# A change to a kernel

A Trainium2 kernel in Tile. Each change is traced through the code before it is run; then its result is given, and at the end why.

## The inputs

From the reference program:

~~~python
D_MODEL = 2048
BATCH = 1
SEQ = 256
DEPTH = 1
CHUNK = 64
Q_BLOCK = 128
N_MEM = 256
EPS = 1e-6
D_FF = 5504
MLA_HEADS = 8
QK_NOPE = 128
QK_ROPE = 64
V_HEAD = 128
Q_LORA = 512
KV_LORA = 256
ROPE_THETA = 10000.0
RWKV_HEADS = 16
RWKV_HEAD = 64
RWKV_WIDTH = RWKV_HEADS * RWKV_HEAD
DECAY_LORA = 64
A_LORA = 64
GATE_LORA = 128
LNX_EPS = 64e-5
MEM_HEADS = 4
MEM_HEAD = 256
N_BRANCH = 2
MLA_COLS = Q_LORA + KV_LORA + QK_ROPE
RWKV_COLS = 3 * RWKV_WIDTH + DECAY_LORA + A_LORA + GATE_LORA
GATE_COLS = N_BRANCH * D_MODEL
IN_COLS = MLA_COLS + RWKV_COLS + GATE_COLS
kernel_name = 'hybrid_mla_rwkv7_gated_macaron_layer'
~~~

The reference program's inputs, by name, type and shape:

~~~text
x: float32 [1, 256, 2048]
mem: float32 [1, 256, 2048]
positions: int32 [1, 256]
n_ffn1_pre: float32 [1, 2048]
n_ffn1_post: float32 [1, 2048]
w_ffn1_gate: float32 [1, 2048, 5504]
w_ffn1_up: float32 [1, 2048, 5504]
w_ffn1_down: float32 [1, 5504, 2048]
n_mix_pre: float32 [1, 2048]
n_mix_post: float32 [1, 2048]
w_in: float32 [1, 2048, 8256]
b_gate: float32 [1, 4096]
n_q_lat: float32 [1, 512]
w_uq: float32 [1, 512, 1536]
n_kv_lat: float32 [1, 256]
w_ukv: float32 [1, 256, 2048]
w_oa: float32 [1, 1024, 2048]
mu_shift: float32 [1, 3328]
w0: float32 [1, 1024]
w_w2: float32 [1, 64, 1024]
a0: float32 [1, 1024]
w_a2: float32 [1, 64, 1024]
w_g2: float32 [1, 128, 1024]
k_k: float32 [1, 1024]
k_a: float32 [1, 1024]
r_k: float32 [1, 16, 64]
lnx_w: float32 [1, 1024]
lnx_b: float32 [1, 1024]
w_ob: float32 [1, 1024, 2048]
w_o: float32 [1, 2048, 2048]
n_x_pre: float32 [1, 2048]
n_x_post: float32 [1, 2048]
n_mem: float32 [1, 2048]
w_cq: float32 [1, 2048, 1024]
w_ckv: float32 [1, 2048, 2048]
w_co: float32 [1, 1024, 2048]
n_ffn2_pre: float32 [1, 2048]
n_ffn2_post: float32 [1, 2048]
w_ffn2_gate: float32 [1, 2048, 5504]
w_ffn2_up: float32 [1, 2048, 5504]
w_ffn2_down: float32 [1, 5504, 2048]
~~~

## The kernel

This version passes the check below. Parts that the changes do not touch are left out, as marked.

~~~python
import math
from contextlib import ExitStack, contextmanager
import numpy as np
import concourse.bass as bass
import concourse.tile as tile
from concourse import mybir
from concourse.masks import make_identity
from concourse._compat import with_exitstack
F32 = mybir.dt.float32
F32R = mybir.dt.float32r
I32 = mybir.dt.int32
AF = mybir.ActivationFunctionType
ALU = mybir.AluOpType
AX = mybir.AxisListType
PSUM = bass.MemoryType.PSUM
P = 128
D = 2048
T = 256
NT = T // P
KD = D // P
DFF = 5504
KF = DFF // P
EPS = 1e-6
# ... lines 24 to 44 left out
NC = T // CHUNK
GP = 4
HEADS_G = 2 * GP
PAIRS = 2 * GP
LNX_EPS = 64e-5
# ... lines 50 to 65 left out
class Layer:
    def __init__(self, ctx, tc, a):
# ... lines 68 to 75 left out
        self.stat = mk("stat", 4)
# ... lines 77 to 79 left out
        self.psm = mk("psm", 4, space=PSUM)
# ... lines 81 to 88 left out
        self.mhalf = self.const.tile([P, 1], F32, tag="mhalf", name="mhalf")
        nc.gpsimd.memset(self.mhalf, -0.5)
        self.pad(self.const, 128)
        warm = self.const.tile([P, 1], F32, tag="warm", name="warm")
        nc.scalar.activation(out=warm, in_=self.mhalf, func=AF.Copy, scale=self.mhalf)
# ... lines 94 to 99 left out
        self.X = self.hpool.tile([P, NT, D], F32, tag="big", name="X")
# ... lines 101 to 105 left out
    def c(self, name, rows=P):
        o = 0
        for n, w in CST.items():
            if n == name:
                return self.cst[:rows, o : o + w]
            o += w
    @contextmanager
    def priority(self, base):
        keep = self.tc.cur_priority
        self.tc.cur_priority = base
        yield
        self.tc.cur_priority = keep
    @contextmanager
    def hot(self):
        keep = self.tc.cur_priority
        self.tc.cur_priority = self.hot_next
        yield
        self.hot_next = self.tc.cur_priority
        self.tc.cur_priority = keep
    @contextmanager
    def ahead(self, n):
        self.tc.cur_priority -= n
        yield
        self.tc.cur_priority += n
    def weave(self, hot, first, fill, second):
        at = {0: first, 1: second}
        def run(i, g):
            with self.priority(at[i]):
                v = next(g, None)
                at[i] = self.tc.cur_priority
            return v
        with self.tc.manual_schedule(engines={mybir.EngineType.PE}):
            owed = 0.0
            while (want := run(0, hot)) is not None:
                while (not want()) if callable(want) else owed < want:
# ... lines 141 to 147 left out
    def after(self, ins, prev):
        same = ins.ins.engine == prev.ins.engine
        kind = mybir.DependencyClass.NoSync if same else mybir.DependencyClass.Sync
        self.tc.add_manual_dep(
            ins.ins, prev.ins.name, mybir.DependencyInfo(kind, mybir.DependencyReason.DATA), reason="order")
    def weights(self, w, nk, c0, n, feed=None, still=False):
        nc = self.nc
        kt = WT // n
        for k in range(0, nk, kt):
# ... lines 157 to 164 left out
            for j in range(0, m, step):
# ... lines 166 to 169 left out
                with self.ahead(self.lead):
                    cast = nc.scalar.copy(out=hi[:, e], in_=raw[:, e])
                    self.last_split = nc.vector.tensor_sub(
                        out=lo[:, e], in0=raw[:, e], in1=hi[:, e].bitcast(F32))
                if self.hold:
                    for ins, prev in zip((cast, self.last_split), self.hold.pop(0)):
                        if prev is not None:
                            self.after(ins, prev)
                for i in range(j, j + step):
                    yield k + i, hi[:, i * n : (i + 1) * n], lo[:, i * n : (i + 1) * n]
# ... lines 180 to 182 left out
    def lin_ch_steps(self, w, nk, c0, n, x, evac, feed=None):
        nc = self.nc
        nt = n // P
        ps = [self.psm.tile([P, 2, T], F32, tag="mm", name="mm") for _ in range(nt)]
        for k, hi, lo in self.weights(w, nk, c0, n, feed, True):
# ... lines 188 to 195 left out
            yield k
# ... lines 197 to 201 left out
    def lin_tok(self, *args):
        for _ in self.lin_tok_steps(*args):
            pass
    def lin_tok_steps(self, w, nk, c0, n, xh, xl, evac, skew=0):
        nc = self.nc
        ps = [self.psm.tile([P, n], F32, tag="mm", name="mm") for _ in range(NT)]
        def part(x, t, k):
            return x[t][:, k, :] if isinstance(x, list) else x[:, k, t * P : (t + 1) * P]
        def step(t, k, hi, lo):
            nc.tensor.matmul(ps[t], part(xh, t, k), hi, start=(k == 0), stop=False)
            nc.tensor.matmul(ps[t], part(xh, t, k), lo, start=False, stop=False)
            self.last_mm = nc.tensor.matmul(ps[t], part(xl, t, k), hi, start=False, stop=(k == nk - 1))
        held = []
        for k, hi, lo in self.weights(w, nk, c0, n):
            if k >= nk - skew:
                held.append((k, hi, lo))
                continue
            for t in range(NT):
                step(t, k, hi, lo)
                yield k
        for t in range(NT):
            for h in held:
                step(t, *h)
            if skew:
                evac(t, ps[t])
        if not skew:
            for t in range(NT):
                evac(t, ps[t])
    def rstd(self, ss, n, half=False):
# ... lines 231 to 233 left out
        tot = self.stat.tile([P, 1], F32, tag="tot", name="tot")
        r = self.stat.tile([P, 1], F32, tag="rstd", name="rstd", bufs=8)
        add = f * EPS
        if m > 1:
            nc.vector.tensor_reduce(out=tot, in_=ss[:, : m - 1], axis=AX.X, op=ALU.add)
            nc.vector.tensor_scalar(out=tot, in0=tot, scalar1=f / n, scalar2=add, op0=ALU.mult, op1=ALU.add)
            add = tot
        nc.vector.tensor_scalar(
            out=r, in0=ss[:, m - 1 : m], scalar1=f / n, scalar2=add, op0=ALU.mult, op1=ALU.add)
        nc.gpsimd.tensor_tensor(out=r, in0=r, in1=self.mhalf, op=ALU.pow)
        return r
    def row(self, r):
        nc = self.nc
        ps = self.pss.tile([P, T], F32, tag="sm", name="rB")
        for t in range(NT):
            nc.tensor.matmul(
                ps[:, t * P : (t + 1) * P], r[t].broadcast_to([P, P]), self.ident, start=True, stop=True)
        out = self.stat.tile([P, T], F32, tag="row", name="row", bufs=2)
        nc.scalar.copy(out=out, in_=ps)
        return out
    def lazy_row(self, r):
        made = []
        def get():
            if not made:
                made.append(self.row(r() if callable(r) else r))
            return made[0]
        return get
    def sumsq(self, src, acc):
        n = src.shape[-1]
        junk = self.tmp.tile([P, 512], F32, tag="junk", name="junk")
        return self.nc.scalar.activation(out=junk[:, :n], in_=src, func=AF.Square, accum_out=acc)
    def split(self, src, hi, lo, g=None):
# ... lines 266 to 268 left out
        return (
            nc.scalar.activation(out=hi, in_=src, func=AF.Copy, scale=g),
            nc.vector.scalar_tensor_tensor(
                out=lo, in0=src, scalar=g, in1=hi.bitcast(F32), op0=ALU.mult, op1=ALU.subtract))
    def transposed(self, src, hi, lo, gain, t, k0):
        nc = self.nc
        m = src.shape[-1] // P
        pt = self.pst.tile([P, m, P], F32, tag="tr", name="tr")
        for j in range(m):
            nc.tensor.transpose(pt[:, j, :], src[:, j * P : (j + 1) * P], self.ident)
        s = slice(t * P, (t + 1) * P)
        if isinstance(hi, list):
            self.split(pt, hi[t][:, k0 : k0 + m, :], lo[t][:, k0 : k0 + m, :])
            return
        if gain is None:
            self.split(pt, hi[:, k0 : k0 + m, s], lo[:, k0 : k0 + m, s])
            return
        for j in range(m):
            self.split(pt[:, j, :], hi[:, k0 + j, s], lo[:, k0 + j, s], self.col(gain, k0 + j))
    def pre_norm(self, gain, update, spill=None, hold=False):
        nc = self.nc
        h = self.hpool.tile([P, KD, 2, T], F32R, tag="hT", name="hT", bufs=1)
        hi, lo = h[:, :, 0, :], h[:, :, 1, :]
        ss = [self.stat.tile([P, 4], F32, tag="ss", name="ss") for _ in range(NT)]
        done = []
        for c in range(4):
            s = slice(c * 512, (c + 1) * 512)
            pts = [self.pst.tile([P, 2, T], F32, tag="tr", name="tr") for _ in range(2)]
            for t in range(NT):
                new = update(t, s)
                if hold and c + t > 2:
                    self.after(new, done[c + t - 3][1])
                for j in range(4):
                    nc.tensor.transpose(
                        pts[j // 2][:, j % 2, t * P : (t + 1) * P],
                        self.X[:, t, (c * 4 + j) * P : (c * 4 + j + 1) * P], self.ident)
                if spill is not None:
                    nc.sync.dma_start(out=spill[t * P : (t + 1) * P, s], in_=self.X[:, t, s])
# ... lines 307 to 309 left out
            done.append(last)
            for t in range(NT):
                square = self.sumsq(self.X[:, t, s], ss[t][:, c : c + 1])
                if hold:
                    self.after(square, last[0])
# ... lines 315 to 318 left out
    def pre_norm_input(self, srcT, gain, pool):
        nc = self.nc
        h = pool.tile([P, KD, 2, T], F32R, tag="hT", name="hT", bufs=1)
# ... lines 322 to 329 left out
    def input_stats(self, blocks):
        made = []
        def r():
            if not made:
                ss = [self.stat.tile([P, 4], F32, tag="ss", name="ss") for _ in range(NT)]
# ... lines 335 to 340 left out
    def post_norm(self, lin, post, half):
        nc = self.nc
        y = self.hpool.tile([P, NT, D], F32, tag="big", name="y")
        ss = [self.stat.tile([P, 4], F32, tag="ss", name="ss") for _ in range(NT)]
        before = self.last_split
        r = {}
        for c in range(4):
            g = self.gp.tile([P, 512], F32, tag="g", name="g")
            s = slice(c * 512, (c + 1) * 512)
            self.after(nc.sync.dma_start(out=g, in_=post[:, s].partition_broadcast(P)), before)
# ... lines 351 to 356 left out
        def update(t, s, shared=False):
            x = self.X[:, t, s]
            if shared:
                nc.scalar.activation(out=y[:, t, s], in_=y[:, t, s], func=AF.Copy, scale=r[t])
                nc.gpsimd.tensor_add(out=x, in0=x, in1=y[:, t, s])
                return
            return nc.vector.scalar_tensor_tensor(
                out=x, in0=y[:, t, s], scalar=r[t], in1=x, op0=ALU.mult, op1=ALU.add)
        return update
    def ffn(self, normed, wg, wu, wd, post):
        nc = self.nc
        h, _, row, *feed = normed
        with self.tc.tile_pool(name="hid", bufs=1) as hid:
            mh = hid.tile([P, KF, T], F32R, tag="mh", name="mh")
            ml = hid.tile([P, KF, T], F32R, tag="ml", name="ml")
            for c0 in range(0, DFF, 256):
                n = min(256, DFF - c0)
                gate = {}
                def ev_gate(j, ps):
                    sg = hid.tile([P, T], F32, tag="sg", name="sg", bufs=2)
                    nc.vector.tensor_mul(sg, ps, row())
                    nc.scalar.activation(out=sg, in_=sg, func=AF.Silu)
                    nc.vector.tensor_mul(sg, sg, row())
                    gate[j] = sg
# ... lines 381 to 384 left out
                if c0 == 0:
                    both = (self.lin_ch_steps(wg, KD, c0, n, h, ev_gate, *feed),
                            self.lin_ch_steps(wu, KD, c0, n, h, ev_up))
                    for k in range(0, KD + 4, 4):
# ... lines 389 to 392 left out
                self.lin_ch(wg, KD, c0, n, h, ev_gate)
                self.lin_ch(wu, KD, c0, n, h, ev_up)
            return self.post_norm(
                lambda c, ev: self.lin_tok(wd, KF, c * 512, 512, mh, ml, ev, SKEW * (c == 3)), post, True)
    def rope_tables(self, tp):
# ... lines 398 to 407 left out
        for out, turn, shift in ((self.sin, 0.0, 0.0), (self.cos, 0.25, math.pi / 2)):
            k = tp.tile([P, NT, 32], F32, tag="rok", name="rok", bufs=2)
            r = tp.tile([P, NT, 32], F32, tag="ror", name="ror", bufs=2)
            nc.vector.tensor_scalar(
                out=k, in0=ang, scalar1=1.0 / (2.0 * math.pi), scalar2=turn, op0=ALU.mult, op1=ALU.add)
            nc.vector.tensor_scalar(
                out=k, in0=k, scalar1=ROUND_MAGIC, scalar2=ROUND_MAGIC, op0=ALU.add, op1=ALU.subtract)
            src = ang
            for part in TWO_PI_PARTS:
                nc.vector.scalar_tensor_tensor(
                    out=r, in0=k, scalar=-part, in1=src, op0=ALU.mult, op1=ALU.add)
                src = r
            nc.vector.tensor_scalar(
                out=r, in0=r, scalar1=shift, scalar2=3.1415925, op0=ALU.add, op1=ALU.min)
            nc.vector.tensor_scalar_max(r, r, -3.1415925)
            nc.scalar.activation(out=out, in_=r, func=AF.Sin)
    def rope(self, pool, x1, x2, o1, o2, t):
# ... lines 425 to 427 left out
        bc = lambda tb: tb[:, t, :].unsqueeze(1).broadcast_to(shape)
        cos, sin = bc(self.cos), bc(self.sin)
# ... lines 430 to 437 left out
    def latent_norm(self, pool, ps, r, n, hi, lo, gain, t):
        nc = self.nc
        ss = self.stat.tile([P, 1], F32, tag="ss1", name="ss1")
        self.sumsq(ps, ss)
        nc.vector.tensor_scalar(out=ss, in0=ss, scalar1=r[t], scalar2=r[t], op0=ALU.mult, op1=ALU.mult)
# ... lines 443 to 445 left out
        nc.scalar.activation(out=cn[:, :n], in_=ps, func=AF.Copy, scale=q)
        self.transposed(cn[:, :n], hi, lo, gain, t, 0)
    def softmax(self, pool, sc, scale):
        nc = self.nc
        n = sc.shape[-1]
        mx = self.stat.tile([P, 1], F32, tag="mx", name="mx")
        sm = self.stat.tile([P, 1], F32, tag="sm", name="sm")
        nc.vector.tensor_reduce(out=mx, in_=sc, axis=AX.X, op=ALU.max)
        nc.vector.tensor_scalar_mul(mx, mx, -scale)
        p = pool.tile([P, 256], F32, tag="p", name="p", bufs=3)
        nc.scalar.activation(out=p[:, :n], in_=sc, func=AF.Exp, bias=mx, scale=scale, accum_out=sm)
# ... lines 457 to 459 left out
    def mla_latents(self, mp, pool, normed):
        nc, w_in = self.nc, self.a["w_in"]
        h, r, _ = normed
# ... lines 463 to 469 left out
        self.lin_tok(w_in, KD, 0, 512, h[:, :, 0], h[:, :, 1],
                     lambda t, ps: self.latent_norm(mp, ps, r, 512, self.cqh, self.cql, "n_q_lat", t))
        def ev(t, ps):
            self.latent_norm(mp, ps[:, :256], r, 256, self.ckh, self.ckl, "n_kv_lat", t)
            kr = pool.tile([P, 2, 2, 32], F32, tag="kr", name="kr", bufs=2)
            x1, x2 = ps[:, 256:288].unsqueeze(1), ps[:, 288:320].unsqueeze(1)
# ... lines 476 to 483 left out
        self.lin_tok(w_in, KD, 512, 320, h[:, :, 0], h[:, :, 1], ev)
    def mla_heads(self, pool):
# ... lines 486 to 490 left out
        for c in range(4):
            psk = [self.psm.tile([P, T], F32, tag="mm", name="mm") for _ in range(2)]
            psv = [self.psm.tile([P, T], F32, tag="mm", name="mm") for _ in range(2)]
# ... lines 494 to 499 left out
                    s = slice(j * 256, j * 256 + P)
                    nc.tensor.matmul(psk[j], hi[:, s], kh[:, k, :], start=first, stop=False)
                    nc.tensor.matmul(psk[j], hi[:, s], kl[:, k, :], start=False, stop=False)
                    nc.tensor.matmul(psk[j], lo[:, s], kh[:, k, :], start=False, stop=last)
                for t in range(NT):
                    s = slice(t * P, (t + 1) * P)
                    nc.tensor.matmul(psv[t], kh[:, k, s], hv, start=first, stop=False)
                    nc.tensor.matmul(psv[t], kh[:, k, s], lv, start=False, stop=False)
                    nc.tensor.matmul(psv[t], kl[:, k, s], hv, start=False, stop=last)
# ... lines 509 to 514 stand in the diff
                qn = pool.tile([P, 2, P], F32, tag="qn", name="qn", bufs=2)
                qr = pool.tile([P, 2, 64], F32, tag="qr", name="qr", bufs=2)
                nc.scalar.copy(out=qn, in_=v[:, :, :128])
                self.rope(pool, v[:, :, 128:160], v[:, :, 160:192], qr[:, :, :32], qr[:, :, 32:], t)
                pt = self.pst.tile([P, 3, P], F32, tag="tr", name="tr")
                for j in range(2):
                    nc.tensor.transpose(pt[:, j, :], qn[:, j, :], self.ident)
                nc.tensor.transpose(pt[:, 2, :], qr.rearrange("p a b -> p (a b)"), self.ident)
                s = slice(t * P, (t + 1) * P)
                nc.scalar.copy(out=self.qnT[:, 2 * c : 2 * c + 2, s], in_=pt[:, :2, :])
                nc.vector.tensor_copy(out=self.qrT[:, c, s], in_=pt[:, 2, :])
            self.lin_tok(a["w_uq"], 4, c * 384, 384, self.cqh, self.cql, ev)
    def mla_attend(self, pool):
# ... lines 528 to 532 left out
        scale = 192.0 ** -0.5
        for h in range(8):
            pt = self.pst.tile([P, 3, P], F32, tag="tr", name="tr")
            for qb in range(NT):
# ... lines 537 to 543 left out
                p = self.softmax(pool, sc[:, :n], scale)
# ... lines 545 to 553 left out
    def rw_columns(self, pool):
# ... lines 555 to 562 left out
        ):
            so, n = COLS[src]
            nc.vector.tensor_scalar(
                out=self.k2[:, o : o + n], in0=self.cols[:, so : so + n],
                scalar1=m, scalar2=b, op0=ALU.mult, op1=ALU.add)
# ... lines 568 to 572 left out
    def shifted(self, pool, out, ps, row, mu, omu):
# ... lines 574 to 576 left out
        nc.scalar.activation(out=out, in_=x, func=AF.Copy, scale=omu)
        nc.vector.scalar_tensor_tensor(
            out=out[:, 1:], in0=x[:, : T - 1], scalar=mu, in1=out[:, 1:], op0=ALU.mult, op1=ALU.add)
# ... lines 580 to 583 left out
    def rw_proj_rk_steps(self, pool, normed, g):
        h, _, row = normed
        w_in = self.a["w_in"]
        r = pool.tile([P, GP, T], F32, tag="r", name="r")
        k = pool.tile([P, GP, T], F32, tag="k", name="k")
        for dst, base, nm in ((k, 1856, "k"), (r, 832, "r")):
            for sl in range(2):
                def ev(j, ps):
                    p = 2 * sl + j
                    self.shifted(pool, dst[:, p, :], ps, row, self.col("mu_" + nm, g * GP + p), self.col2("omu_" + nm, g * GP + p))
                for _ in self.lin_ch_steps(w_in, KD, base + g * 512 + sl * 256, 256, h, ev):
                    yield 2 * CH_US
        self.rk = r, k
    def rw_proj_lora(self, pool, normed):
        h, _, row = normed
        nc = self.nc
        self.twa = pool.tile([P, T], F32, name="twa")
        self.sg = pool.tile([P, T], F32, name="sg")
        def ev(j, ps):
            dst, nm = self.sg, ("wa", "g")[j]
            self.shifted(pool, dst, ps, row, self.col("mu_" + nm, 0), self.col2("omu_" + nm, 0))
            if j == 0:
                nc.scalar.activation(out=self.twa[:64], in_=dst[:64], func=AF.Tanh)
                nc.scalar.copy(out=self.twa[64:], in_=dst[64:])
            else:
# ... lines 609 to 617 stand in the diff
        nc.gpsimd.memset(z, 0.0)
        for c in range(2):
            nc.gpsimd.dma_start(out=self.vraw[0:1, c * 512 : (c + 1) * 512], in_=z)
        for c in range(2):
            s = slice(c * 512, (c + 1) * 512)
            mu = self.gp.tile([P, 512], F32, tag="g", name="g")
            nc.sync.dma_start(out=mu, in_=self.a["mu_v"][:, s].partition_broadcast(P))
            def ev(t, ps):
                cur = mp.tile([P, 512], F32, tag="hn", name="vc", bufs=2)
                prev = pool.tile([P, 512], F32, tag="vp", name="vp", bufs=2)
# ... lines 628 to 638 stand in the diff
        self.bk = pool.tile([P, 2, NC, GP, 64], F32, tag="bk", name="bk")
        self.wc = pool.tile([P, NC, PAIRS], F32, tag="wc", name="wc")
        self.osc = self.dram.tile([T, 1024], F32, name="osc")
    def rw_prep(self, pool, g, bon, ready):
        nc, a = self.nc, self.a
        p4 = lambda nm: pool.tile([P, GP, T], F32, tag="p4", name=nm, bufs=6)
# ... lines 645 to 651 stand in the diff
            pl = (self.pss.tile([P, 2, T], F32, tag="sm", name="lora"), self.pst.tile([P, 2, T], F32, tag="tr", name="lora"))
            for j in range(2):
                p = 2 * p2 + j
                for x in range(2):
                    q = slice(x * 64, (x + 1) * 64)
                    with self.hot():
                        nc.tensor.matmul(
                            pl[x][:, j, :], ww[q, p * P : (p + 1) * P], self.twa[q], start=True, stop=True)
            for j in range(2):
                p = 2 * p2 + j
                for x, (dst, bias) in enumerate(((lw, "hw0"), (ta, "ha0"))):
                    nc.scalar.activation(
                        out=dst[:, p, :], in_=pl[x][:, j, :], func=AF.Tanh,
                        bias=self.col2(bias, g * GP + p), scale=0.5)
        scan = pool.tile([P, NC, CHUNK], F32, tag="ww", name="scan", bufs=2)
# ... lines 667 to 669 left out
        yield ready
        r, k = self.rk
        for p in range(GP):
            nc.scalar.activation(out=kk[:, p, :], in_=k[:, p, :], func=AF.Copy, scale=self.col("k_k", g * GP + p))
        nc.vector.tensor_scalar(
            out=lw, in0=lw, scalar1=1.0, scalar2=-0.5 * KAPPA, op0=ALU.add, op1=ALU.mult)
        for p in range(GP):
            nc.vector.tensor_tensor_scan(
                out=lw[:, p, :], data0=scan, data1=lw[:, p, :], initial=0.0, op0=ALU.mult, op1=ALU.add)
        sq = p4("sq")
        nc.scalar.activation(out=sq, in_=kk, func=AF.Square)
        yield 9.0
        sel = self.c("sel").rearrange("p (a b) -> p a b", a=GP)
        ssp = self.pss.tile([P, NT, HEADS_G], F32, tag="sm", name="ssp")
        for t in range(NT):
            for p in range(GP):
                with self.hot():
                    nc.tensor.matmul(
                        ssp[:, t, :], sq[:, p, t * P : (t + 1) * P], sel[:, p, :],
                        start=(p == 0), stop=(p == GP - 1))
        rt = self.stat.tile([P, NT, HEADS_G], F32, tag="rt", name="rt")
        nc.vector.tensor_scalar_max(rt, ssp, 1e-24)
        nc.gpsimd.tensor_tensor(
            out=rt, in0=rt, in1=self.mhalf.unsqueeze(2).broadcast_to([P, NT, HEADS_G]), op=ALU.pow)
        x = pool.tile([P, NT, GP, P], F32, tag="p4", name="bych", bufs=6)
        for t in range(NT):
            for h in range(2):
                nc.vector.tensor_copy(
                    out=x[:, t, :, h * 64 : (h + 1) * 64],
                    in_=rt[:, t, h * GP : (h + 1) * GP].unsqueeze(2).broadcast_to([P, GP, 64]))
        yield 6.0
        for p2 in range(GP // 2):
# ... lines 702 to 707 left out
            nc.vector.scalar_tensor_tensor(
                out=kk[:, 2 * p2 : 2 * p2 + 2, :], in0=kk[:, 2 * p2 : 2 * p2 + 2, :], scalar=-1.0, in1=ps,
                op0=ALU.mult, op1=ALU.mult)
        kf = p4("kf")
        for p in range(GP):
            pg = g * GP + p
            nc.vector.tensor_scalar(
                out=kf[:, p, :], in0=ta[:, p, :], scalar1=self.col2("hka", pg), scalar2=self.col2("omhka", pg),
                op0=ALU.mult, op1=ALU.add)
        nc.vector.tensor_mul(k, k, kf)
        nc.vector.tensor_scalar(out=ta, in0=ta, scalar1=1.0, scalar2=-0.5, op0=ALU.add, op1=ALU.mult)
        nc.vector.tensor_mul(ta, ta, kk)
        rk = p4("rk")
        for p in range(GP):
            nc.vector.scalar_tensor_tensor(
                out=rk[:, p, :], in0=r[:, p, :], scalar=self.col("r_k", g * GP + p), in1=k[:, p, :],
                op0=ALU.mult, op1=ALU.mult)
        yield 13.0
        for t in range(NT):
# ... lines 727 to 731 left out
            nc.vector.tensor_copy(
                out=bon[:, t].rearrange("p (h b) -> p h b", h=2)[:, :, GP * g : GP * g + GP],
                in_=pb.rearrange("p (h b) -> p h b", h=2))
        e1 = pool.tile([P, GP, NC, CHUNK + 1], F32, tag="e1", name="e1")
        e2 = p4("e2")
# ... lines 737 to 739 left out
        nc.scalar.activation(out=e2, in_=lw, func=AF.Exp, scale=-1.0)
# ... lines 741 to 750 left out
    def rw_gram(self, G, g):
        nc = self.nc
        mask = self.c("gram").unsqueeze(1).broadcast_to([P, 2 * GP, 64])
        for cc in range(NC // 2):
# ... lines 755 to 764 left out
            nc.vector.tensor_mul(
                G[:, cc, g].rearrange("p e j x -> p (e j) x"), ps.rearrange("p e j x -> p (e j) x"), mask)
            nc.scalar.copy(out=self.bk[:, g, 2 * cc : 2 * cc + 2], in_=pt)
            yield 1.3
    def rw_inverse(self, pool, G):
        nc = self.nc
        C = CHUNK
        nb = 64
        LT = pool.tile([2 * nb, C, C], F32, tag="p4", name="LT", bufs=6)
        TT = pool.tile([2 * nb, C, C], F32, tag="p4", name="TT", bufs=6)
        tm = pool.tile([2 * nb, C, C], F32, tag="p4", name="tm", bufs=6)
        ld = self.dram.tile([2, NC // 2, 2, 2 * GP, C, C], F32, name="ld")
        td = self.dram.tile([2, NC // 2, 2, 2 * GP, C, C], F32, name="td")
        gv = G.rearrange("p c g e j x -> p c g (e j) x")
        for g in range(2):
            for cc in range(0, 4, 2):
                for q in range(2):
                    rows = slice(64 * q, 64 * q + C)
                    for i in range(cc, cc + 2):
                        nc.sync.dma_start(
                            out=ld[q, i, g].rearrange("b s t -> s b t"), in_=gv[rows, i, g, :, :C])
# ... lines 786 to 788 left out
        for s in range(C - 1):
            n = C - 1 - s
            sh = [2 * nb, s + 1, n]
            nc.vector.tensor_mul(
                tm[:, : s + 1, :n], TT[:, : s + 1, s : s + 1].broadcast_to(sh),
                LT[:, s : s + 1, s + 1 :].broadcast_to(sh))
            nc.vector.tensor_add(TT[:, : s + 1, s + 1 :], TT[:, : s + 1, s + 1 :], tm[:, : s + 1, :n])
        self.inverted = nc.sync.dma_start(out=td.rearrange("q c g b s t -> (q c g b) s t"), in_=TT)
        for cc in range(4):
            for q in range(2):
                rows = slice(64 * q, 64 * q + C)
                nc.sync.dma_start(
                    out=gv[rows, cc].rearrange("p g b x -> p (g b) x")[:, :, :C],
                    in_=td[q, cc].rearrange("g b s t -> s (g b) t"))
# ... lines 803 to 811 stand in the diff
        heads = [(p, h) for p in range(PAIRS) for h in range(2)]
        block = lambda rows, c, p, cols: G[rows, c // 2, p // GP, c % 2, p % GP, cols]
        at = lambda h, x: slice(64 * h + 32 * x, 64 * h + 32 * x + 32)
        flat = lambda x: x.rearrange("q p v -> q (p v)")
        S2 = pool.tile([P, 2, PAIRS, 64], F32, tag="e1", name="S")
        S = None
        self.last_o = []
        def from_values(c, uv):
            po = self.pss.tile([P, PAIRS, 64], F32, tag="sm", name="po")
            for p, h in heads:
# ... lines 822 to 827 left out
        yield 59.0
        for c in range(NC):
            uv = uvs[c]
            if c + 2 < NC:
                uvs.append(self.rw_values(pool, c + 2))
            if S is not None:
                for p, h in heads:
                    rows = self.half(h)
                    nc.tensor.matmul(
                        po[rows, p, :], self.ar[rows, p // GP, c, p % GP, :], S[rows, p, :], start=False,
                        stop=(p == PAIRS - 1))
            rhs = pool.tile([P, PAIRS, 64], F32, tag="ww", name="rhs", bufs=2)
            nc.scalar.copy(out=rhs, in_=po)
            if c:
                yield 2.0
            pu = [self.pst.tile([P, PAIRS, 64], F32, tag="tr", name="pu") for h in range(2)]
            for p, h in heads:
                rows = at(h, 0)
                nc.tensor.matmul(
                    pu[h][rows, p, :], block(rows, c, p, slice(0, 32)), rhs[rows, p, :], start=True, stop=True)
            for h, copy in enumerate((nc.scalar.copy, nc.vector.tensor_copy)):
                copy(out=flat(uv[at(h, 0)]), in_=flat(pu[h][at(h, 0)]))
            yield 2.2
            if c < NC - 1:
                pn = self.pst.tile([P, PAIRS, 64], F32, tag="tr", name="pn")
                for p, h in heads:
                    rows = self.half(h)
                    nc.tensor.matmul(
                        pn[rows, p, :], self.bk[rows, p // GP, c, p % GP, :], uv[rows, p, :], start=True, stop=True)
                Sn = S2[:, c % 2]
                w = self.wc[:, c].unsqueeze(2).broadcast_to([P, PAIRS, 64])
                if S is None:
                    nc.vector.tensor_mul(Sn, pn, w)
                else:
                    nc.vector.tensor_add(Sn, S, pn)
                    self.last_S = nc.vector.tensor_mul(Sn, Sn, w)
            for p, h in heads:
# ... lines 865 to 873 left out
            for h in range(2):
                last = nc.gpsimd.dma_start(
                    out=self.osc[c * CHUNK : (c + 1) * CHUNK, h * 512 : (h + 1) * 512], in_=flat(o[at(h, 1)]))
            self.last_o.append(last)
            if c < NC - 1:
                yield 1.4
    def rw_scale(self, pool, t, h, bon, behind):
        nc, a = self.nc, self.a
        cs = slice(h * 512, (h + 1) * 512)
        ts = slice(t * P, (t + 1) * P)
        H = HEADS_G
        rows = pool.tile([P, 2, 512], F32, tag="p4", name="lnx", bufs=6)
        for j, n in enumerate(("lnx_w", "lnx_b")):
# ... lines 887 to 921 stand in the diff
        b = self.gp.tile([P, 512], F32, tag="g", name="g")
        nc.sync.dma_start(out=b, in_=self.a["b_gate"][:, c * 512 : (c + 1) * 512].partition_broadcast(P))
        def ev(t, ps):
            x = pool.tile([P, 512], F32, tag="hn", name="gt", bufs=2)
            nc.vector.scalar_tensor_tensor(out=x, in0=ps, scalar=r[t], in1=b, op0=ALU.mult, op1=ALU.add)
            nc.scalar.activation(out=x, in_=x, func=AF.Tanh, scale=0.5)
            use(t, x)
        for _ in self.lin_tok_steps(self.a["w_in"], KD, 4160 + c * 512, 512, h[:, :, 0], h[:, :, 1], ev):
            yield TOK_US
# ... lines 931 to 933 left out
    def out_a_steps(self, ya, blocks=range(4)):
        for c in blocks:
            s = slice(c * 512, (c + 1) * 512)
            for _ in self.lin_tok_steps(
                    self.a["w_oa"], 8, c * 512, 512, self.oTh, self.oTl,
                    lambda t, ps: self.nc.scalar.copy(out=ya[:, t, s], in_=ps)):
                yield TOK_US
    def mix(self, normed, xsp, stop=None):
# ... lines 942 to 944 left out
        with tc.tile_pool(name="mixp", bufs=1) as mp:
            self.cst = mp.tile([P, NCST], F32, name="cst")
            nc.scalar.dma_start(out=self.cst, in_=a["cst"])
            self.pad(mp, 96)
            with tc.tile_pool(name="mla", bufs=1) as pool:
                self.rope_tables(pool)
                self.rw_columns(mp)
                self.mla_latents(mp, pool, normed)
                self.rw_proj_lora(mp, normed)
                self.rw_proj_v(mp, pool, normed)
                self.pad(mp, 320)
                self.mla_heads(pool)
                self.mla_attend(pool)
                rk = self.rw_proj_rk(mp, normed, 0)
            if stop == "ya":
                self.out_a(ya)
                self.X = ya
                return
            with tc.tile_pool(name="rwkv", bufs=1) as pool:
                bon = mp.tile([P, NT, 2 * PAIRS], F32, name="bon")
                self.rw_alloc(pool)
                base = tc.cur_priority
                self.hot_next, B, C, E = base, base + 20000, base + 60000, base + 100000
                zh, zl, found = [], [], set()
                def z_tiles(where, *tags):
                    for x, tag in zip((zh, zl), tags):
                        x.append(where.tile([P, 8, P], F32R, tag=tag, name="z"))
                def fill():
                    yield from self.out_a_steps(ya, range(2))
                    yield from self.rw_proj_rk_steps(mp, normed, 1)
                    found.add("rk")
                    yield from self.out_a_steps(ya, range(2, 4))
                    found.add("ya")
                    for c in range(8):
                        s = slice(c % 4 * 512, (c % 4 + 1) * 512)
                        def use0(t, x):
                            nc.vector.scalar_tensor_tensor(
                                out=ya[:, t, s], in0=x, scalar=1.0, in1=ya[:, t, s], op0=ALU.add, op1=ALU.mult)
                        def use1(t, x):
                            nc.gpsimd.dma_start(out=t1d[t * P : (t + 1) * P, s], in_=x)
                        yield from self.gate_steps(mp, normed, c, use0 if c < 4 else use1)
                def rwkv():
                    yield from self.rw_prep(pool, 0, bon, 0.0)
                    yield from self.rw_prep(pool, 1, bon, lambda: "rk" in found)
                    yield lambda: "ya" in found
                    yield 2.0
                    G = self.hpool.tile([P, NC // 2, 2, 2, GP, 64], F32, tag="big", name="G")
                    tc.cur_priority = base
# ... lines 993 to 1034 stand in the diff
                self.lead = LEAD
                tc.cur_priority = E + 20000
                m2 = self.hpool.tile([P, KD, 2, T], F32R, tag="hT", name="mT", bufs=1)
                mh, ml = m2[:, :, 0], m2[:, :, 1]
                if stop == "yb":
                    self.X = self.hpool.tile([P, NT, D], F32, tag="big", name="yb")
                for c in range(4):
                    s = slice(c * 512, (c + 1) * 512)
                    def ev(t, ps):
                        if stop == "yb":
                            return nc.scalar.copy(out=self.X[:, t, s], in_=ps)
                        t1 = pool.tile([P, 2, 512], F32, tag="p4", name="t1", bufs=6)
                        nc.gpsimd.dma_start(out=t1[:, 0, :], in_=t1d[t * P : (t + 1) * P, s])
                        m = t1[:, 1, :]
                        nc.vector.scalar_tensor_tensor(
                            out=m, in0=t1[:, 0, :], scalar=1.0, in1=ps, op0=ALU.add, op1=ALU.mult)
# ... lines 1051 to 1053 left out
                    self.lin_tok(a["w_ob"], 8, c * 512, 512, zh, zl, ev)
# ... lines 1055 to 1063 left out
        self.X = self.hpool.tile([P, NT, D], F32, tag="big", name="X")
        for t in range(NT):
            self.after(nc.sync.dma_start(out=self.X[:, t, :], in_=xsp[t * P : (t + 1) * P, :]), self.last_mm)
        return self.post_norm(
            lambda c, ev: self.lin_tok(a["w_o"], KD, c * 512, 512, mh, ml, ev, SKEW * (c == 3)), a["n_mix_post"], False)
    def xattn(self, update):
        nc, a, tc = self.nc, self.a, self.tc
        with tc.tile_pool(name="xat", bufs=1) as pool:
# ... lines 1072 to 1075 left out
            def kv(h):
                self.lin_ch(a["w_ckv"], KD, h * 512, 256, mem,
                            lambda j, ps: nc.vector.tensor_mul(kT[:, 2 * h + j, :], ps, mrow()),
                            feed if h == 0 else None)
                self.lin_tok(a["w_ckv"], KD, h * 512 + 256, 256, mem[:, :, 0], mem[:, :, 1],
                             lambda t, ps: nc.scalar.activation(
                                 out=v[:, t, h * 256 : (h + 1) * 256], in_=ps, func=AF.Copy, scale=mr()[t]))
            for h in range(2):
                kv(h)
            base = tc.cur_priority
            with self.priority(base + 1000):
                for h in range(2, 3):
                    kv(h)
                after = tc.cur_priority
            hq, _, row = self.pre_norm("n_x_pre", update)
            tc.cur_priority = after
            o = pool.tile([P, 2, 8, T], F32R, name="oT")
            def query(h):
                q = pool.tile([P, 2, T], F32, tag="q", name="q", bufs=4)
                self.lin_ch(a["w_cq"], KD, h * 256, 256, hq,
# ... lines 1096 to 1117 left out
            qs.append(query(2))
            attend(1, qs[1])
            qs.append(query(3))
# ... lines 1121 to 1123 left out
            return self.post_norm(
                lambda c, ev: self.lin_tok(a["w_co"], 8, c * 512, 512, o[:, 0], o[:, 1], ev, SKEW * (c == 3)), a["n_x_post"], False)
    def store(self, update):
        for t in range(NT):
            for c in (3, 0, 1, 2):
                s = slice(c * 512, (c + 1) * 512)
                update(t, s, c == 3)
                self.nc.sync.dma_start(out=self.a["out"][t * P : (t + 1) * P, s], in_=self.X[:, t, s])
@with_exitstack
def layer(ctx: ExitStack, tc, a, stop=None):
    L = Layer(ctx, tc, a)
    def block(t, c):
        if c % 2 == 0:
            s = slice(c * 512, (c + 2) * 512)
            load = tc.nc.sync.dma_start(out=L.X[:, t, s], in_=a["x"][t * P : (t + 1) * P, s])
            L.after(load, L.last_split)
        return L.X[:, t, c * 512 : (c + 1) * 512]
    h, feed = L.pre_norm_input(a["xT"], "n_ffn1_pre", L.hpool)
    normed = (h, *L.input_stats(block), feed)
    update = L.ffn(normed, a["w_ffn1_gate"], a["w_ffn1_up"], a["w_ffn1_down"], a["n_ffn1_post"])
# ... lines 1144 to 1154 left out
    normed = L.pre_norm("n_ffn2_pre", update, hold=True)
    update = L.ffn(normed, a["w_ffn2_gate"], a["w_ffn2_up"], a["w_ffn2_down"], a["n_ffn2_post"])
    L.store(update)
_WEIGHTS = (
    "w_ffn1_gate", "w_ffn1_up", "w_ffn1_down", "w_in", "w_uq", "w_ukv", "w_oa", "w_w2", "w_a2", "w_g2", "w_ob",
    "w_o", "w_cq", "w_ckv", "w_co", "w_ffn2_gate", "w_ffn2_up", "w_ffn2_down",
)
_CUTS = {
    "w_ffn1_gate": 256, "w_ffn1_up": 256, "w_ffn1_down": 512, "w_uq": 384, "w_ukv": 512, "w_oa": 512, "w_ob": 512,
    "w_in": [512, 320] + [256] * 8 + [512] * 2 + [256] + [512] * 8,
# ... lines 1165 to 1167 left out
def _tiles(w, cuts):
# ... lines 1169 to 1171 left out
    for n in cuts:
        kt = WT // n
        for k in range(0, nk, kt):
            out.append(w[k * P : (k + kt) * P, c0 : c0 + n].reshape(-1, P, n).transpose(1, 0, 2).reshape(-1))
# ... lines 1176 to 1178 left out
def _layout(inputs):
    f = lambda n: np.ascontiguousarray(np.asarray(inputs[n]))
    arr = {"x": f("x")[0], "mem": f("mem")[0], "positions": f("positions")[0].reshape(NT, P).T}
    for n in ("x", "mem"):
        arr[n + "T"] = arr[n].T.reshape(KD, P, T).transpose(1, 0, 2)
# ... lines 1184 to 1187 left out
    mu = f("mu_shift")[0]
    heads = np.arange(1024).reshape(2 * GP, 2, 64).transpose(1, 0, 2).reshape(-1)
    arr["w_in"] = np.concatenate([arr["w_in"][:, :2880], arr["w_in"][:, 2880 + heads], arr["w_in"][:, 3904:]], axis=1)
    arr["mu_v"] = mu[2048:3072][heads].reshape(1, -1)
    arr["w_ob"] = arr["w_ob"][heads]
    for n in ("w_g2", "lnx_w", "lnx_b"):
        arr[n] = arr[n][:, heads]
# ... lines 1195 to 1197 left out
    for n in COLS:
        v = {"mu_r": mu[:1024], "mu_k": mu[1024:2048], "mu_wa": mu[3072:3200], "mu_g": mu[3200:3328]}.get(n)
        v = f(n)[0].reshape(-1) if v is None else v
        cols.append(v.reshape(-1, P).T)
    arr["cols"] = np.concatenate(cols, axis=1)
# ... lines 1203 to 1218 left out
~~~

## The check

Each version is built for the chip and then run in the instruction-level simulator with its race detector on. The run must end, and the outputs must be finite and agree with the reference within bounds. A version can fail by a data race, a semaphore race, a deadlock, NaN or inf, wrong values, a read of memory that it has not written, or a refusal by the build. The simulator fills memory that was never written with NaN and refuses most reads of bytes that still belong to an earlier tile. Tile gives a tile its slot at its first write; tiles of one tag take their slots in the order in which the code first writes them, while other ready work may be reordered; a deadlock over slots is found when the kernel is built.

## Change 1, to the kernel above

~~~diff
--- before.py
+++ after.py
@@ -509,6 +509,8 @@
             for j in range(2):
                 nc.scalar.copy(out=self.knT[:, 2 * c + j, :], in_=psk[j])
                 nc.scalar.copy(out=self.mv[:, j, c * 256 : (c + 1) * 256], in_=psv[j])
+            if c == 1:
+                self.do_later()
         for c in range(4):
             def ev(t, ps):
                 v = ps.rearrange("p (h c) -> p h c", c=192)
@@ -609,9 +611,14 @@
                 nc.scalar.activation(out=dst, in_=dst, func=AF.Tanh, scale=0.5)
                 nc.vector.tensor_scalar(out=dst, in0=dst, scalar1=0.5, scalar2=0.5, op0=ALU.mult, op1=ALU.add)
         self.lin_ch(self.a["w_in"], KD, 3904, 256, h, ev)
+    def do_later(self):
+        for f in self.later:
+            f()
+        self.later = []
     def rw_proj_v(self, mp, pool, normed):
         h, r, _ = normed
         nc = self.nc
+        self.later = []
         self.vraw = self.dram.tile([T + 1, 1024], F32, name="vraw")
         self.vsh = self.dram.tile([T, 1024], F32, name="vsh")
         z = mp.tile([1, 512], F32, tag="hn", name="vz", bufs=2)
@@ -628,11 +635,15 @@
                 nc.scalar.activation(out=cur, in_=ps, func=AF.Copy, scale=r[t])
                 nc.gpsimd.dma_start(out=self.vraw[1 + t * P : 1 + (t + 1) * P, s], in_=cur)
                 nc.gpsimd.dma_start(out=prev, in_=self.vraw[t * P : (t + 1) * P, s])
-                nc.vector.tensor_sub(prev, prev, cur)
-                nc.vector.tensor_mul(prev, prev, mu)
-                nc.vector.tensor_add(prev, prev, cur)
-                nc.gpsimd.dma_start(out=self.vsh[t * P : (t + 1) * P, s], in_=prev)
-            self.lin_tok(self.a["w_in"], KD, 2880 + c * 512, 512, h[:, :, 0], h[:, :, 1], ev)
+                def shift(t=t, s=s, mu=mu):
+                    self.after(nc.vector.tensor_sub(prev, prev, cur), self.last_split)
+                    nc.vector.tensor_mul(prev, prev, mu)
+                    nc.vector.tensor_add(prev, prev, cur)
+                    nc.gpsimd.dma_start(out=self.vsh[t * P : (t + 1) * P, s], in_=prev)
+                self.later.append(shift)
+            for k in self.lin_tok_steps(self.a["w_in"], KD, 2880 + c * 512, 512, h[:, :, 0], h[:, :, 1], ev):
+                if k == 8:
+                    self.do_later()
     def rw_alloc(self, pool):
         self.pad(pool, 384)
         self.ar = pool.tile([P, 2, NC, GP, 64], F32, tag="ar", name="ar")
@@ -645,7 +656,7 @@
         ww = pool.tile([P, 512], F32, tag="ww", name="ww", bufs=2)
         cs = slice(g * 512, (g + 1) * 512)
         nc.gpsimd.dma_start(out=ww[:64], in_=a["w_w2"][:, cs])
-        nc.gpsimd.dma_start(out=ww[64:], in_=a["w_a2"][:, cs])
+        self.small = nc.gpsimd.dma_start(out=ww[64:], in_=a["w_a2"][:, cs])
         yield 8.0
         lw, ta, kk = p4("lw"), p4("ta"), p4("kk")
         for p2 in range(GP // 2):
@@ -803,9 +814,11 @@
     def rw_values(self, pool, c):
         uv = pool.tile([P, PAIRS, 64], F32, tag="uv", name="uv", bufs=3)
         for h in range(2):
-            self.nc.gpsimd.dma_start(
+            load = self.nc.gpsimd.dma_start(
                 out=uv[64 * h + 32 : 64 * h + 64].rearrange("s p v -> s (p v)"),
                 in_=self.vsh[c * CHUNK : (c + 1) * CHUNK, h * 512 : (h + 1) * 512])
+            if c < 3:
+                self.after(load, self.small)
         return uv
     def rw_chain(self, pool, G):
         nc = self.nc
@@ -887,35 +900,52 @@
             self.after(nc.gpsimd.dma_start(out=rows[:, j, :], in_=a[n][:, cs].partition_broadcast(P)), behind)
         ab = pool.tile([P, 2, 512], F32, tag="p4", name="ab", bufs=6)
         self.after(nc.gpsimd.dma_start(out=ab[:, 1, :], in_=self.vsh[ts, cs]), behind)
-        v = ab[:, 1, :].rearrange("p (h v) -> p h v", v=64)
-        scaled = nc.vector.tensor_mul(v, v, bon[:, t, h * H : (h + 1) * H].unsqueeze(2).broadcast_to([P, H, 64]))
-        self.after(scaled, self.last_S)
-        nc.vector.tensor_add(ab[:, 1, :], ab[:, 1, :], rows[:, 1, :])
-        pg = self.psm.tile([P, 512], F32, tag="mm", name="pg")
-        nc.tensor.matmul(pg, self.sg[:, ts], self.wg2[:, cs], start=True, stop=True)
-        self.after(nc.vector.tensor_mul(ab[:, 0, :], rows[:, 0, :], pg), self.last_S)
-        nc.vector.tensor_mul(ab[:, 1, :], ab[:, 1, :], pg)
-        return ab
-    def rw_group_norm(self, pool, t, h, ab):
+        def arithmetic():
+            v = ab[:, 1, :].rearrange("p (h v) -> p h v", v=64)
+            scaled = nc.vector.tensor_mul(
+                v, v, bon[:, t, h * H : (h + 1) * H].unsqueeze(2).broadcast_to([P, H, 64]))
+            self.after(scaled, self.last_S)
+            nc.vector.tensor_add(ab[:, 1, :], ab[:, 1, :], rows[:, 1, :])
+            pg = self.psm.tile([P, 512], F32, tag="mm", name="pg")
+            nc.tensor.matmul(pg, self.sg[:, ts], self.wg2[:, cs], start=True, stop=True)
+            self.after(nc.vector.tensor_mul(ab[:, 0, :], rows[:, 0, :], pg), self.last_S)
+            nc.vector.tensor_mul(ab[:, 1, :], ab[:, 1, :], pg)
+            yield ab
+        return arithmetic()
+    def rw_group_norm(self, pool, t, ab):
         nc = self.nc
         H = HEADS_G
-        ov = pool.tile([P, 2, 512], F32, tag="p4", name="ov", bufs=6)
-        nc.gpsimd.dma_start(out=ov[:, 0, :], in_=self.osc[t * P : (t + 1) * P, h * 512 : (h + 1) * 512])
-        o, sq = (ov[:, j, :].rearrange("p (h v) -> p h v", v=64) for j in range(2))
+        ovs = []
+        for h in range(2):
+            ov = pool.tile([P, 2, 512], F32, tag="p4", name="ov", bufs=6)
+            nc.gpsimd.dma_start(out=ov[:, 0, :], in_=self.osc[t * P : (t + 1) * P, h * 512 : (h + 1) * 512])
+            ovs.append(ov)
+        heads = lambda ov, j: ov[:, j, :].rearrange("p (h v) -> p h v", v=64)
         bc = lambda x: x.unsqueeze(2).broadcast_to([P, H, 64])
-        mean = self.stat.tile([P, H], F32, tag="gm", name="gm")
-        var = self.stat.tile([P, H], F32, tag="gv", name="gv")
-        nc.vector.tensor_reduce(out=mean, in_=o, axis=AX.X, op=ALU.add)
-        nc.vector.tensor_scalar_mul(mean, mean, 1.0 / 64)
-        nc.vector.tensor_sub(o, o, bc(mean))
-        nc.scalar.activation(out=sq, in_=o, func=AF.Square)
-        nc.vector.tensor_reduce(out=var, in_=sq, axis=AX.X, op=ALU.add)
-        nc.vector.tensor_scalar(out=var, in0=var, scalar1=1.0 / 64, scalar2=LNX_EPS, op0=ALU.mult, op1=ALU.add)
-        nc.gpsimd.tensor_tensor(out=var, in0=var, in1=self.mhalf.broadcast_to([P, H]), op=ALU.pow)
-        nc.vector.tensor_mul(o, o, bc(var))
-        nc.vector.tensor_mul(ov[:, 0, :], ov[:, 0, :], ab[:, 0, :])
-        nc.vector.tensor_add(ov[:, 0, :], ov[:, 0, :], ab[:, 1, :])
-        return ov[:, 0, :]
+        yield
+        behind = self.last_S if t == 0 else self.last_split
+        var = []
+        for ov in ovs:
+            o, sq = heads(ov, 0), heads(ov, 1)
+            mean = self.stat.tile([P, H], F32, tag="gm", name="gm")
+            var.append(self.stat.tile([P, H], F32, tag="gv", name="gv"))
+            self.after(nc.vector.tensor_reduce(out=mean, in_=o, axis=AX.X, op=ALU.add), behind)
+            nc.vector.tensor_scalar_mul(mean, mean, 1.0 / 64)
+            nc.vector.tensor_sub(o, o, bc(mean))
+            nc.vector.tensor_mul(sq, o, o)
+            nc.vector.tensor_reduce(out=var[-1], in_=sq, axis=AX.X, op=ALU.add)
+            nc.vector.tensor_scalar(
+                out=var[-1], in0=var[-1], scalar1=1.0 / 64, scalar2=LNX_EPS, op0=ALU.mult, op1=ALU.add)
+            nc.gpsimd.tensor_tensor(out=var[-1], in0=var[-1], in1=self.mhalf.broadcast_to([P, H]), op=ALU.pow)
+        yield
+        behind = self.last_S if t == 0 else self.last_split
+        for h, ov in enumerate(ovs):
+            o = heads(ov, 0)
+            self.after(nc.vector.tensor_mul(o, o, bc(var[h])), behind)
+            nc.vector.tensor_mul(ov[:, 0, :], ov[:, 0, :], ab[t, h][:, 0, :])
+            nc.vector.tensor_add(ov[:, 0, :], ov[:, 0, :], ab[t, h][:, 1, :])
+        self.normed = [ov[:, 0, :] for ov in ovs]
+        yield
     def gate_steps(self, pool, normed, c, use):
         nc = self.nc
         h, r, _ = normed
@@ -993,42 +1023,50 @@
                     for g in range(2):
                         yield from self.rw_gram(G, g)
                     self.rw_inverse(pool, G)
-                    keep = tc.cur_priority
-                    tc.cur_priority = E
-                    self.wg2 = pool.tile([P, 1024], F32, tag="p4", name="wg2", bufs=6)
-                    self.after(nc.gpsimd.dma_start(out=self.wg2, in_=a["w_g2"]), self.inverted)
-                    E2 = tc.cur_priority
-                    tc.cur_priority = keep
-                    ab, z = {}, {}
+                    E2, ab, scale, norm = E, {}, {}, {}
                     def low(f, *args):
                         nonlocal E2
                         with self.priority(E2):
                             v = f(*args)
                             E2 = tc.cur_priority
                         return v
-                    chain = self.rw_chain(pool, G)
-                    for i, want in enumerate(chain):
-                        if len(self.last_o) == 2 and (0, 0) not in ab:
+                    def behind_chunk(n):
+                        if n == 1:
+                            self.wg2 = pool.tile([P, 1024], F32, tag="p4", name="wg2", bufs=6)
+                            self.after(nc.gpsimd.dma_start(out=self.wg2, in_=a["w_g2"]), self.last_o[0])
+                        if n in (1, 7):
                             for h in range(2):
-                                ab[0, h] = low(self.rw_scale, pool, 0, h, bon, self.inverted)
-                        if len(self.last_o) == 4 and (0, 0) not in z:
+                                scale[n // 7, h] = self.rw_scale(pool, n // 7, h, bon, self.last_o[n - 1])
+                        if n == 3:
                             for h in range(2):
-                                z[0, h] = low(self.rw_group_norm, pool, 0, h, ab[0, h])
-                        if len(self.last_o) == 6 and not zh:
-                            low(z_tiles, mp, "r", "k")
+                                ab[0, h] = next(scale[0, h])
+                        if n == 4:
+                            norm[0] = self.rw_group_norm(pool, 0, ab)
+                        if n in (4, 5, 6):
+                            next(norm[0])
+                        if n == 7:
+                            z_tiles(mp, "r", "k")
                             for h in range(2):
-                                low(self.transposed, z[0, h], zh, zl, None, 0, 4 * h)
-                        if len(self.last_o) == 7 and (1, 0) not in ab:
-                            for h in range(2):
-                                ab[1, h] = low(self.rw_scale, pool, 1, h, bon, self.last_o[5])
+                                self.transposed(self.normed[h], zh, zl, None, 0, 4 * h)
+                    seen = 0
+                    for want in self.rw_chain(pool, G):
+                        if len(self.last_o) > seen:
+                            seen = len(self.last_o)
+                            low(behind_chunk, seen)
                         yield want
                     tc.cur_priority = E2
+                    norm[1] = self.rw_group_norm(pool, 1, ab)
+                    next(norm[1])
                     for h in range(2):
-                        z[1, h] = self.rw_group_norm(pool, 1, h, ab[1, h])
+                        ab[1, h] = next(scale[1, h])
+                    yield 10.0
+                    next(norm[1])
+                    yield 7.0
+                    next(norm[1])
                     z_tiles(pool, "ar", "bk")
-                    yield 26.0
+                    yield 9.0
                     for h in range(2):
-                        self.transposed(z[1, h], zh, zl, None, 1, 4 * h)
+                        self.transposed(self.normed[h], zh, zl, None, 1, 4 * h)
                         yield 5.0
                 self.lead = FIRST
                 self.weave(rwkv(), C, fill(), B)
~~~

### Trace

1. The diff, hunk by hunk.
   - `mla_heads`: calls `do_later()` at `c == 1`.
   - `rw_proj_v`: the three vector ops and the `vsh` store become `shift`, run at `k == 8` of the next block or in `mla_heads`. Touches tags `hn`, `vp`, `g` and DRAM `vsh`.
   - `rw_prep`: keeps `self.small`.
   - `rw_values`: orders loads behind `self.small` for `c < 3`.
   - `rw_scale`: the DMAs issue at once and the arithmetic becomes a generator (tags `p4`, `mm`).
   - `rw_group_norm`: three-stage generator over both `h`, with the square moved to the vector engine (`p4`, `gm`, `gv`).
   - `rwkv`: `behind_chunk(n)` replaces the old tests; the tail interleaves `norm[1]` and `scale[1, h]`.

2. Do the deferred closures hold the right tiles? `t`, `s`, `mu` are default arguments. `prev` and `cur` are locals of one `ev` call, so each call has its own cell. Both are captured correctly.

3. When do the shifts run? `lin_tok_steps` yields k once per t, so `k == 8` comes up twice per block. For c=0, `later` is empty. After c=0 it holds two shifts. The first k=8 yield of c=1 runs both and clears the list; the second finds none. The evacuations of c=1 append two more, run in `mla_heads` at c=1. The `for` exhausts the generator, so its final `evac` calls still happen. All four blocks of `vsh` are written before `rw_values` and `rw_scale` are traced.

4. Slots in that phase: `hn` has 2. Order is vz, vc0, vc1, vc2, vc3. vc1 takes the slot of vz after its row DMAs. vc2 needs vc0 released by shift 0, traced at k=8, earlier than vc2's write. `vp` has 2 and goes the same way. The last two stay live into `mla_heads`, whose printed tiles use `mm`, `qn`, `qr`, `tr`. Lines 486 to 490 are left out. `mu` of c=0 now lives into block 1 beside `mu` of c=1; the buffer count of `gp` is left out. With a single slot, the second load would wait for the shift, and the shift waits only for `last_split`, its tiles and its DMA, not for the second `mu`. That gives no cycle.

5. Edge `self.after(nc.vector.tensor_sub(...), self.last_split)`: both are vector instructions, so it is a same-engine order edge to an instruction traced earlier. The split needs weight slots freed by earlier matmuls, and none of these reads `prev`. Closed.

6. `self.small` is set in `rw_prep` for g=0 and g=1, both consumed before `rw_chain`. The loads for c=0,1,2 are gpsimd DMAs behind a gpsimd DMA, an issue-order edge only. The data order of `uv` against `vsh` does not rest on it: `vsh` is a DRAM tile, and its RAW dependency is tracked.

7. Which n values does the loop see? `last_o` grows once per chunk and `yield 1.4` follows for c=0..6, so `seen` runs 1,2,...,7. The eighth store has no yield after it, and no case asks for n=8. The first yield, `59.0`, has an empty `last_o`.
   - n=1: wg2, then rows and ab for (0,0) and (0,1).
   - n=3: `ab[0, h]`; `last_S` exists, since c=1 set it.
   - n=4: `norm[0]` loads `osc[0:128]`. CHUNK is 32 by the `at` rows, so chunks 0..3 cover it and all four stores are traced.
   - n=5: statistics. n=6: `normed`. n=7: `n // 7` is 1 for `scale`, then z tiles and transposes.
   Each norm generator has three yields and receives three `next` calls. `ab[1, h]` is set before the third `next(norm[1])`.

8. The `p4` slots, 6 in all. The loads of wg2, rows00, ab00, rows01 and ab01 are ordered behind `last_o[0]`, and so behind the inverse, traced earlier; LT, TT and tm are released by then, and the five fill five. After n=3 wg2, ab00, ab01 are live; n=4 adds two ov, five. After n=6 wg2 and the two ov remain. At n=7, rows10, ab10 and rows11 make six, and ab11 is the seventh. Its slot must come from ov0, whose last readers are the transposes, traced after the DMA of ab11.

9. Is that a deadlock? The weave keeps PE in trace order: `manual_schedule(engines={mybir.EngineType.PE})`. The transposes read `self.normed`, finished at n=6, and follow only PE work traced before them. No such matmul needs ab11, as the t=1 arithmetic comes in the tail. Their z tiles reuse `r` and `k`, whose `rw_prep` readers are done. The transposes can therefore run, free ov0, and ab11 gets its slot.

10. Tail: wg2, rows10, ab10, rows11, ab11 and ov10 make six; ov11 is the seventh and is asked for before the arithmetic. rows10 is released by `tensor_mul(ab[:, 0, :], rows[:, 0, :], pg)` of (1,0). That needs `last_S`, wg2, `sg`, an `mm` slot and the DMAs, none involving ov11. The statistics of ov10 wait for `last_split`, also earlier. Again a forward wait without a return edge. The gpsimd queue is not manual, so a load without a slot does not hold other ready work.

11. `mm` has 4 slots. The worst mix is an open fill pair plus pg0 and pg1. Earlier pairs have their evacuations traced. The readers of pg depend on rows, ab and `last_S`, not on the pair. At n=7 and in the tail, a later fill pair waits for pg readers, which wait for ab11, which waits for transposes already earlier on PE. Acyclic.

12. Operands: `nc.vector.tensor_mul(sq, o, o)` reads fp32 SBUF from one start partition, so no quadrant differs; its output is the other half of ov. `gm` and `gv` come from `stat` with 4 buffers and two are live. The pow on gpsimd touches SBUF only. The square leaving ACT changes an engine, not the value beyond rounding.

13. Names: the removed early wg2 load has its first reader at n=3, loaded at n=1. `E2` is local to `rwkv` and `nonlocal` in `low`. `z` has no printed reader left. `osc[128:256]` is read after the chain ends, with stores 4..7 traced. `z_tiles(pool, "ar", "bk")` precedes the t=1 transposes and follows all chain readers.

14. Weighing: no stale read, missing write or unordered pair turned up. The riskiest access is the seventh `p4` tile, ab11 at n=7 and ov11 in the tail. It closes because the transposes of `self.normed[h]`, and the t=1 arithmetic, depend on nothing in the waiting tile. The remaining doubt lies in slot waits through left-out lines. The forecast is a pass.

Verdict before the run: it passes the check (chance of passing: 82 in 100).

### Result

The version passed the check. It also gave the right result on a Trainium2 chip.

## Why change 1 passed

A near version produced NaN or inf:

~~~text
NonfiniteError: vsh_6383 has 16384 nan elements, 100%
~~~

From that version to this one:

~~~diff
--- before.py
+++ after.py
@@ -636,5 +636,5 @@
                 nc.gpsimd.dma_start(out=self.vraw[1 + t * P : 1 + (t + 1) * P, s], in_=cur)
                 nc.gpsimd.dma_start(out=prev, in_=self.vraw[t * P : (t + 1) * P, s])
-                def shift():
+                def shift(t=t, s=s, mu=mu):
                     self.after(nc.vector.tensor_sub(prev, prev, cur), self.last_split)
                     nc.vector.tensor_mul(prev, prev, mu)
~~~

The weak point is the deferral of `shift` in `rw_proj_v`. `prev`, `cur` and `t` belong to one call of `ev`. `s` and `mu` belong to the loop over `c`, and Python looks up a closure's free names when it is called. The two shifts of c=0 run at `k == 8` of c=1, after both names have been rebound. `def shift(t=t, s=s, mu=mu):` fixes them at definition.

The near version had `def shift():`. Its c=0 shifts used the second `mu` and stored into `self.vsh[..., 512:1024]`. The c=1 shifts, run in `mla_heads`, stored there again, with `s` still the last slice. Columns 0 to 511 were never written. The message fits: one `rw_values` load for h=0 reads 32 rows by 512 columns, 16384 elements, all NaN. It names no instruction, so that load is the likely reader; a `rw_scale` load would be 65536 elements. The deciding rule is Python's late binding, seen in the code; the message confirms it.

The kernel before the change ran this arithmetic inside `ev`, before `s` and `mu` moved on. The extra waits for a `p4` slot have no return edge: PE reaches the transposes that free a slot for ab11 without needing ab11, and the t=1 arithmetic that frees one for ov11 does not read ov11.

The trace in hindsight. The forecast was right. Step 2 decided it: "`t`, `s`, `mu` are default arguments"; with step 3's run times it covers the near version's fault, though it does not say that `s` and `mu` are rebound. Step 11 is false at "At n=7 and in the tail, a later fill pair waits for pg readers": at n=7 no `pg` of t=1 exists, since `rw_scale` then only issues loads, and both are made in the tail. The p4 counts of steps 8 and 10 recount to seven wanted against six slots. The pass settles that the build finds no slot cycle, including step 4's doubt over the left-out buffer count of `gp` and step 14's over left-out lines.

To carry over. When work in a loop is deferred into a closure, sort each name it uses into those bound per call and those the loop rebinds before the closure runs, and check that the latter are fixed at definition.
